# A change to a kernel

A Trainium2 kernel in raw Bass. Each change is traced through the code before it is run; then its result is given, and at the end why.

## The inputs

From the reference program:

~~~python
D_MODEL = 1024
BATCH = 1
SEQ = 1024
DEPTH = 1
DEC_BATCH = 8
DEC_SEQ = 1
PAST_LEN = 8192
PAGE_SIZE = 128
N_META = 16
RET_HEADS = 4
RET_HEAD_DIM = 128
RET_W = RET_HEADS * RET_HEAD_DIM
CONV_CH = D_MODEL - RET_W
CONV_WIDTH = 31
CHUNK = 128
ROPE_BASE = 10000.0
D_FF = ((8 * D_MODEL // 3 + 255) // 256) * 256
IN_COLS = 4 * RET_W + 2 * CONV_CH
EPS = 1e-6
kernel_name = "hymba_retnet_conformer_decode_step"
_drawn_inputs = setup_inputs
def setup_inputs(seed: int = 0) -> dict:
    key = jax.random.key(seed)
    ks = jax.random.split(key, 20)
    f32 = jnp.float32
    nrm = lambda k, shape, s: jax.random.normal(k, shape, f32) * s
    gain = lambda k: 1.0 + nrm(k, (DEPTH, D_MODEL), 0.05)
    return {
        "x_prompt": nrm(ks[0], (BATCH, SEQ, D_MODEL), 1.0),
        "x_sample": nrm(ks[1], (DEC_BATCH, DEC_SEQ, D_MODEL), 1.0),
        "state_ret": nrm(ks[2], (DEPTH, DEC_BATCH, RET_HEADS, RET_HEAD_DIM, RET_HEAD_DIM), 0.1),
        "state_conv": nrm(ks[3], (DEPTH, DEC_BATCH, CONV_WIDTH - 1, CONV_CH), 0.5),
        "meta_tokens": nrm(ks[4], (N_META, D_MODEL), 1.0),
        "norm_mix_pre": gain(ks[5]),
        "norm_mix_post": gain(ks[6]),
        "norm_ffn_pre": gain(ks[7]),
        "norm_ffn_post": gain(ks[8]),
        "w_in": nrm(ks[9], (DEPTH, D_MODEL, IN_COLS), D_MODEL ** -0.5),
        "conv_w": nrm(ks[10], (DEPTH, CONV_WIDTH, CONV_CH), CONV_WIDTH ** -0.5),
        "conv_b": nrm(ks[11], (DEPTH, CONV_CH), 0.02),
        "conv_ln_g": 1.0 + nrm(ks[12], (DEPTH, CONV_CH), 0.05),
        "conv_ln_b": nrm(ks[13], (DEPTH, CONV_CH), 0.02),
        "w_out": nrm(ks[14], (DEPTH, RET_W + CONV_CH, D_MODEL), (RET_W + CONV_CH) ** -0.5),
        "w_ffn_in": nrm(ks[15], (DEPTH, D_MODEL, 2 * D_FF), D_MODEL ** -0.5),
        "w_ffn_out": nrm(ks[16], (DEPTH, D_FF, D_MODEL), D_FF ** -0.5),
    }
def setup_inputs(seed=0):
    import zlib
    import numpy as np
    out = dict(_drawn_inputs(seed))
    spreads = {}
    factors = {'conv_ln_b': 4.899}
    for name, (base, spread) in spreads.items():
        noise = np.random.default_rng([zlib.crc32(name.encode()), seed]).standard_normal(out[name].shape)
        drawn = base * np.exp(spread * noise) if base else spread * noise
        out[name] = __import__('jax').numpy.asarray(drawn.astype(out[name].dtype))
    for name, factor in factors.items():
        out[name] = (out[name] * factor).astype(out[name].dtype)
    return out
~~~

## The kernel

This version passes the check below. Parts that the changes do not touch are left out, as marked.

~~~python
from contextlib import ExitStack
import concourse.bass as bass
from concourse import mybir
ALU = mybir.AluOpType
ACT = mybir.ActivationFunctionType
AX_X = mybir.AxisListType.X
F32 = mybir.dt.float32
F32R = mybir.dt.float32r
P = 128
D = 1024
SEQ = 1024
META = 16
NS = 8
H = 4
DH = 128
RW = H * DH
CC = D - RW
CT = CC // P
CW = 31
DFF = 2816
KT = D // P
EPS = 1e-6
PAST = 8192
ROPE_BASE = 10000.0
T_IN = META + SEQ + NS
T_OUT = SEQ + NS
TILES = SEQ // P
IN_CHUNKS = [(0, 350), (350, 350), (700, T_IN - 700)]
OC = T_OUT // 3
OUT_CHUNKS = [(i * OC, OC) for i in range(3)]
# ... lines 31 to 33 left out
SLOTS = 4
FRAW = 3
FSLOTS = 6
N_IN = 24
N_OUT = 8
# ... lines 39 to 45 stand in the diff
def gammas():
    return [1.0 - 2.0 ** (-5.0 - h) for h in range(H)]
def build(nc, x_prompt, x_sample, state_ret, state_conv, meta, n_mix_pre, n_mix_post, n_ffn_pre,
# ... lines 49 to 52 left out
    with ctx:
        def at(name, shape, off, dt=F32):
            return nc.alloc_sbuf_tensor_at(name, shape, dt, offset=off)
        def sem(name):
            return ctx.enter_context(nc.semaphore(name))
        A = (nc.sbuf_base + 31) // 32 * 32
        half_in, half_out = KT * T_IN * 4, KT * T_OUT * 4
        B = A + 2 * half_in
        C = B + 2 * half_in
# ... lines 62 to 65 left out
        mix_hi = at("mix_hi", [P, KT, T_OUT], A, F32R)
        mix_lo = at("mix_lo", [P, KT, T_OUT], A + half_out, F32R)
# ... lines 68 to 73 left out
        tile_b = T_IN * 4
        qT = at("qT", [P, H, T_IN], B)
        kT = at("kT", [P, H, T_IN], B + 4 * tile_b)
        vT = at("vT", [P, H, T_IN], B + 8 * tile_b)
        gT = at("gT", [P, H, T_IN], B + 12 * tile_b)
        rope = at("rope", [P, 2, T_IN], B + 12 * tile_b)
        swp = at("swp", [P, 2, 350], B + 14 * tile_b)
        rc = at("rc", [P, 2, 350], B + 15 * tile_b)
        junk0 = at("junk0", [P, D], B + 15 * tile_b)
        mixT = at("mixT", [P, KT, T_OUT], B)
        xf_hi = at("xf_hi", [P, KT, T_OUT], B, F32R)
        xf_lo = at("xf_lo", [P, KT, T_OUT], B + half_out, F32R)
        g_last = at("g_last", [P, D], B)
        o_last = at("o_last", [P, 9, D], B + 4096)
        raw = at("raw", [P, SLOTS, D], C)
        state_sb = at("state_sb", [P, H, NS, DH], C)
        w_hi = at("w_hi", [P, SLOTS, D], C + SLOTS * 4096, F32R)
        w_lo = at("w_lo", [P, SLOTS, D], C + SLOTS * 4096 + SLOTS * 4096, F32R)
# ... lines 92 to 118 left out
        ys = at("ys", [P, CT, NS], small + 1152)
        ysc = at("ysc", [P, CT, NS], small + 1280)
        st = at("st", [P, 160], small + 1408)
        nhalf = at("nhalf", [P, H], small + 2048)
        osT = at("osT", [P, H, NS], small + 2080)
        ost = at("ost", [H * NS, DH], small + 2208)
        h = [at(f"h{t}", [P, D], DD + 4096 * t if t < 5 else h_late + 4096 * (t - 5)) for t in range(9)]
        ident = t_sm[:, 0:P]
        last_u = R[0:CW - 1, 1].rearrange("p a n -> p (a n)")
        new_u = sqj[0:NS, :, :].rearrange("p a n -> p (a n)")
        ps = ctx.enter_context(nc.psum_tensor("ps", [P, 8, 512], F32))
        ps2 = ps[:, :, :].rearrange("p (a b) n -> p a (b n)", b=2)
# ... lines 131 to 137 left out
        s_whi, s_wlo = sem("w_hi_done"), sem("w_lo_done")
        s_job = sem("in_job_done")
# ... lines 140 to 146 left out
        s_vTt, s_S, s_vtok, s_ktok, s_st, s_O, s_kv, s_R, s_sq, s_red, s_ovar, s_orstd, s_on, s_oT, s_ret, s_rhi, s_rlo = (
            sem(n) for n in ("v_transposed", "scores_done", "v_tok_done", "k_tok_done", "scores_masked", "o_done",
                             "kv_done", "R_done", "o_squared", "o_sumsq", "o_var", "o_rstd", "o_normed",
                             "oT_done", "ret_out", "ret_hi", "ret_lo"))
        s_kcol, s_sgam, s_vb, s_vbd = (sem(n) for n in (
            "k_sample_scaled", "state_decayed", "v_sample_spread", "state_updated"))
        s_rp, s_cpout, s_csout = sem("ret_prompt_out"), sem("conv_prompt_out"), sem("conv_sample_out")
# ... lines 154 to 162 stand in the diff
        s_gains = sem("gains_in")
        s_h_in = [sem(f"h_in{t}") for t in range(9)]
        s_mT, s_mss, s_mvar, s_mr, s_mg, s_h, s_hss, s_hvar, s_hr, s_hs, s_hT, s_fhi, s_flo = (sem(n) for n in (
            "mix_transposed", "mix_sumsq", "mix_var", "mix_rstd", "mix_scaled", "h_done", "h_sumsq", "h_var",
            "h_rstd", "h_scaled", "h_transposed", "xf_hi_done", "xf_lo_done"))
        fraw_in = [sem(f"ffn_raw_in{r}") for r in range(FRAW)]
        f_whi, f_wlo = sem("ffn_w_hi"), sem("ffn_w_lo")
        s_gate, s_up, s_silu, s_prod, s_ahi, s_alo, s_down, s_acc, s_accz = (sem(n) for n in (
# ... lines 171 to 174 left out
        s_yout = sem("y_out")
        block = ctx.enter_context(nc.Block())
        CREDIT_AB = 6
        def in_bank(r, c):
            return (r % 2) * 3 + c
        def three_pass(out, hi, lo, mhi, mlo, first, last):
            nc.tensor.matmul(out, hi, mhi, start=first, stop=False)
# ... lines 182 to 188 stand in the diff
            return META + NS if t == 0 else P
        @block.sync
        def _(sp):
# ... lines 192 to 214 left out
            with sp.Fori(2, 6) as g:
                for r in range(SLOTS):
                    sp.wait_ge(s_wlo, SLOTS * g + r + 1)
                    sp.dma_start(raw[:, r, :].rearrange("p (k n) -> p k n", k=KT),
                                 w_in_v[:, :, bass.ds((g - 2) * RW + r * P, P)]).then_inc(raw_in[r], 16)
            sp.wait_ge(s_wlo, SLOTS + N_IN)
            for i in range(H):
                sp.dma_start(state_sb[:, i], state_ret[0, :, i].rearrange("b d e -> d b e")).then_inc(s_state[i], 16)
            sp.wait_ge(s_smc, 2)
            sp.dma_start(conv_prompt[0, 0], last_u).then_inc(s_cpout, 16)
# ... lines 225 to 241 stand in the diff
            sp.dma_start(gain_fp[:, :], n_ffn_pre[0:1, :].to_broadcast([P, D])).then_inc(s_gains, 16)
            for t in range(5):
                sp.dma_start(h[t][:, :], x_prompt[0, t * P:(t + 1) * P, :]).then_inc(s_h_in[t], 16)
            sp.wait_ge(s_wlo, SLOTS + N_IN + N_OUT)
            with sp.Fori(0, NG) as g:
                for r in range(FSLOTS):
                    sp.wait_ge(f_wlo, FSLOTS * g + r + 1)
                    if r < 4:
                        src = w_gu_v[:, :, bass.ds(g * (2 * P) + (r // 2) * P + (r % 2) * DFF, P)]
                        dst = f_raw[:, r % FRAW, :].rearrange("p (k n) -> p k n", k=KT)
                    else:
                        src = w_ffn_out[0, bass.ds(g * (2 * P) + (r - 4) * P, P), :]
                        dst = f_raw[:, r % FRAW, :]
                    sp.dma_start(dst, src).then_inc(fraw_in[r % FRAW], 16)
            sp.wait_ge(s_up, 6 * NG)
            sp.dma_start(g_last[:, :], n_ffn_post[0:1, :].to_broadcast([P, D])).then_inc(s_glast, 16)
            for t in range(9):
                c0, n = OUT_TILES[t]
                sp.wait_ge(s_y, t + 1)
# ... lines 261 to 267 stand in the diff
        def _(pool):
            g = nc.gpsimd
            def power(dst, src, wait, count, done):
                pool.wait_ge(wait, count)
                g.tensor_tensor(dst, src, nhalf[0:src.shape[0], 0:src.shape[1]], ALU.pow).then_inc(done, 1)
# ... lines 273 to 288 left out
            for j in range(24):
# ... lines 290 to 294 left out
                g.tensor_tensor(sw, sw, rope[:, 1, c0:c0 + n], ALU.mult).then_inc(s_sws, 1)
                pool.wait_ge(s_sws, j + 1)
                pool.wait_ge(s_t1, CREDIT_AB + j + 1)
                g.tensor_tensor(dst, rc[:, j % 2, 0:n], sw, ALU.add).then_inc(s_rot, 1)
                if j % 2:
                    pool_tap(18 + j // 2)
            pool_tap(CW - 1)
            def ln_power(n):
# ... lines 303 to 333 stand in the diff
            def h_power(t):
                n = OUT_TILES[t][1]
                power(st[0:n, 141 + t:142 + t], st[0:n, 132 + t:133 + t], s_hvar, t + 1, s_hr)
# ... lines 337 to 367 left out
        def _(act):
# ... lines 369 to 377 left out
            def x_square(t):
# ... lines 379 to 382 left out
                s.activation(junk0[0:n, :], x_st[0:n, t, :], ACT.Square,
                             accum_out=st[0:n, t:t + 1]).then_inc(s_ss, 1)
            def x_hi(t):
                act.wait_ge(s_xT, t + 1)
                src = ps2[:, t % 4, :].rearrange("p (k n) -> p k n", k=KT)
# ... lines 388 to 390 left out
                else:
                    c0 = META + (t - 1) * P
                    s.copy(xn_hi[:, :, c0:c0 + P], src).then_inc(s_xhi, 1)
            def w_split_hi(n):
                act.wait_ge(raw_in[n % SLOTS], 16 * (n // SLOTS + 1))
                m = n - SLOTS
                if 0 <= m < N_IN - SLOTS:
                    act.wait_ge(s_job, 3 * (m + 1))
# ... lines 399 to 405 stand in the diff
            for t in range(9):
                if t + 2 < 9:
# ... lines 408 to 410 left out
            s.copy(cw[:, :, :], ps[:, 2, 0:CT * (CW + 3)].rearrange("p (a n) -> p a n", a=CT)).then_inc(s_cw, 1)
            for n in range(LEADS):
                w_split_hi(n)
            def tap_product(k):
                w = CW - 1 - k
                win = u[:, 0, META + w:META + w + SEQ]
                if k == 0:
                    act.wait_ge(s_glu, 3)
                    s.activation(cacc[:, 1, :], win, ACT.Identity, bias=cw[:, 0, CW:CW + 1],
                                 scale=cw[:, 0, w:w + 1]).then_inc(s_pprod, 1)
# ... lines 421 to 426 left out
            for un in range(N_IN - SLOTS):
# ... lines 428 to 431 left out
                for c, (c0, n) in enumerate(IN_CHUNKS):
# ... lines 433 to 435 left out
                    src = ps[:, in_bank(un, c), 0:n]
# ... lines 437 to 467 left out
            s.copy(last_u, ps[0:CW - 1, 4, :]).then_inc(s_smc, 1)
            s.copy(new_u, ps[0:NS, 5, :]).then_inc(s_smc, 1)
            s.copy(v_s[:, :, :], ps[0:NS, 2, :].rearrange("p (a n) -> p a n", a=H)).then_inc(s_vs, 1)
            s.copy(ST[0:META, 0], ps[0:META, 0, :].rearrange("p (a n) -> p a n", a=H)).then_inc(s_vm, 1)
            def v_tok(n):
                c0 = META + n * P
# ... lines 474 to 482 stand in the diff
                act.wait_ge(s_nm, n + 1)
                if n >= 2:
# ... lines 485 to 488 left out
                s.activation(yn[0:m, n % 2, :], ps[0:m, y_bank(n), :], ACT.Identity,
                             bias=st[0:m, q + 2:q + 3], scale=st[0:m, q + 1:q + 2]).then_inc(s_yn, 1)
            def y_silu(n):
                m = P if n < TILES else NS
                c0 = META + n * P
                act.wait_ge(s_ynT, n + 1)
                for ct in range(CT):
                    dst = u[:, ct, c0:c0 + P] if n < TILES else ys[:, ct, :]
                    s.activation(dst, ps[:, 7, ct * P:ct * P + m], ACT.Silu,
                                 bias=cw[:, ct, CW + 2:CW + 3], scale=cw[:, ct, CW + 1:CW + 2]).then_inc(s_cs, 1)
            g_silu(1)
            v_tok(0)
            for n in range(TILES):
# ... lines 502 to 509 left out
                    act.wait_ge(s_csout, 32)
                if n >= 1:
# ... lines 512 to 557 stand in the diff
                act.dma_start(h[t][0:n, :], src).then_inc(s_h_in[t], 16)
            def mix_sum(t):
                n = OUT_TILES[t][1]
# ... lines 561 to 565 left out
                s.activation(sq3[0:n, :], ps2[0:n, t % 2, :], ACT.Square,
                             accum_out=st[0:n, 96 + t:97 + t]).then_inc(s_mss, 1)
            def h_sum(t):
# ... lines 569 to 575 left out
                s.activation(sq3[0:n, :], h[t][0:n, :], ACT.Square,
                             accum_out=st[0:n, 123 + t:124 + t]).then_inc(s_hss, 1)
            def xf_split_hi(t):
                c0, n = OUT_TILES[t]
                act.wait_ge(s_hT, t + 1)
                s.copy(xf_hi[:, :, c0:c0 + n],
                       ps2[:, 2 + t % 2, :].rearrange("p (k n) -> p k n", k=KT)[:, :, 0:n]).then_inc(s_fhi, 1)
            act.wait_ge(s_wlo, SLOTS + N_IN + N_OUT)
            for step in range(9 + 4):
                if step < 9:
                    mix_sum(step)
                if 2 <= step < 9 + 2:
# ... lines 588 to 590 left out
            def ffn_hi(slot, raw_slot, count):
                act.wait_ge(fraw_in[raw_slot], count)
                dst = w_hi[:, slot, :] if slot < SLOTS else fx_hi[:, slot - SLOTS, :]
                s.copy(dst, f_raw[:, raw_slot, :]).then_inc(f_whi, 1)
            def ffn_group(i, last):
                for r in (4, 5):
                    act.wait_ge(s_down, 24 * i + 24)
                    act.wait_ge(s_flo, 9)
                    ffn_hi(r, r % FRAW, 32 * i + 32)
                for j in range(6):
                    f, c = divmod(j, 3)
                    c0, n = OUT_CHUNKS[c]
# ... lines 603 to 606 left out
                    s.copy(act_hi[:, f, c0:c0 + n], prod[:, j % 2, :]).then_inc(s_ahi, 1)
# ... lines 608 to 614 left out
            for t in range(9):
                c0, n = OUT_TILES[t]
                act.wait_ge(s_fT, t + 1)
                s.activation(ps2[0:n, 2 + t % 2, :], ps2[0:n, t % 2, :], ACT.Square,
                             accum_out=st[0:n, 86 + 3 * (t % 2):87 + 3 * (t % 2)]).then_inc(s_fss, 1)
        @block.vector
        def _(dve):
# ... lines 622 to 652 left out
            def w_split_lo(n):
                dve.wait_ge(s_whi, n + 1)
                v.tensor_tensor(w_lo[:, n % SLOTS, :], raw[:, n % SLOTS, :],
                                w_hi[:, n % SLOTS, :].bitcast(F32), ALU.subtract).then_inc(s_wlo, 1)
# ... lines 657 to 755 left out
            def k_tok(n):
                c0 = META + n * P
                v.tensor_tensor(kT[:, :, c0:c0 + P], ps[:, 1, :].rearrange("p (a n) -> p a n", a=H),
                                t_sm[:, C_DECEND:C_DECEND + H].unsqueeze(2).to_broadcast([P, H, DH]),
                                ALU.mult).then_inc(s_ktok, 1)
            def ret_out(n):
                c0 = META + n * P
                dve.wait_ge(s_oT, n + 1)
                dve.wait_ge(s_vg, CREDIT_AB + 12 + (4 if c0 + P <= IN_CHUNKS[1][0] else 8 if c0 + P <= IN_CHUNKS[2][0] else 12))
# ... lines 765 to 771 stand in the diff
            def ln_stats(n):
                m = P if n < TILES else NS
                dve.wait_ge(s_yT, n + 1)
                v.bn_stats(st[0:m, 72:78], ps[0:m, y_bank(n), :]).then_inc(s_bn, 1)
                dve.wait_ge(s_bn, n + 1)
                v.bn_aggr(st[0:m, 78:80], st[0:m, 72:78]).then_inc(s_bna, 1)
# ... lines 778 to 781 left out
                v.tensor_scalar(st[0:m, q:q + 1], st[0:m, 79:80], 1.0, EPS, ALU.mult, ALU.add).then_inc(s_lvar, 1)
            def ln_shift(n):
                m = P if n < TILES else NS
                q = 80 + 3 * (n % 2)
# ... lines 786 to 797 stand in the diff
            k_tok(0)
            gam = gammas()
            for n in range(TILES):
                if n + 1 < TILES:
# ... lines 802 to 814 left out
                for hh in range(H):
                    ins = v.scalar_tensor_tensor(out=R[:, (n + 1) % 2, hh, :], in0=R[:, n % 2, hh, :],
                                                 scalar=gam[hh] ** P, in1=ps[:, 4, hh * DH:(hh + 1) * DH],
                                                 op0=ALU.mult, op1=ALU.add)
                ins.then_inc(s_R, 1)
                dve.wait_ge(s_orstd, n + 1)
                c0 = META + n * P
# ... lines 822 to 831 stand in the diff
                if n >= 1:
# ... lines 833 to 860 stand in the diff
                            ALU.subtract).then_inc(s_oslo, 1)
            def f_split_lo(slot, raw_slot, count):
                dve.wait_ge(f_whi, count)
                hi = w_hi[:, slot, :] if slot < SLOTS else fx_hi[:, slot - SLOTS, :]
                lo = w_lo[:, slot, :] if slot < SLOTS else fx_lo[:, slot - SLOTS, :]
                v.tensor_tensor(lo, f_raw[:, raw_slot, :], hi.bitcast(F32), ALU.subtract).then_inc(f_wlo, 1)
# ... lines 867 to 884 left out
            def h_var(t):
                n = OUT_TILES[t][1]
                dve.wait_ge(s_hss, t + 1)
                v.tensor_scalar(st[0:n, 132 + t:133 + t], st[0:n, 123 + t:124 + t], 1.0 / D, EPS,
                                ALU.mult, ALU.add).then_inc(s_hvar, 1)
            def h_scale(t):
# ... lines 891 to 894 left out
                v.scalar_tensor_tensor(out=h_sc[0:n, t % 3, :], in0=h[t][0:n, :],
                                       scalar=st[0:n, 141 + t:142 + t], in1=gain_fp[0:n, :],
                                       op0=ALU.mult, op1=ALU.mult).then_inc(s_hs, 1)
            def xf_split_lo(t):
                c0, n = OUT_TILES[t]
                dve.wait_ge(s_fhi, t + 1)
                v.tensor_tensor(xf_lo[:, :, c0:c0 + n],
                                ps2[:, 2 + t % 2, :].rearrange("p (k n) -> p k n", k=KT)[:, :, 0:n],
                                xf_hi[:, :, c0:c0 + n].bitcast(F32), ALU.subtract).then_inc(s_flo, 1)
            for step in range(9 + 4):
                if 1 <= step < 9 + 1:
                    mix_scale(step - 1)
                if 3 <= step < 9 + 3:
# ... lines 908 to 952 left out
        def _(pe):
            mm = nc.tensor.matmul
            tr = pe.transpose
# ... lines 956 to 977 left out
            def unit(r, c, c0, n, mhi, mlo):
                out = ps[:, in_bank(r, c), 0:n]
                for k in range(KT):
# ... lines 981 to 996 stand in the diff
            project(4, 5, (s_t1, 24), s_vg, IN_CHUNKS, xn_hi, xn_lo, s_job)
            def g_job(j):
                r, (c0, n) = j % H, IN_CHUNKS[j // H]
                if j < H:
                    pe.wait_ge(s_wlo, SLOTS + N_IN - SLOTS + r + 1)
                if j >= 1:
                    pe.wait_ge(s_vg, CREDIT_AB + 12 + j)
# ... lines 1004 to 1064 left out
            def y_tok(n):
# ... lines 1066 to 1076 left out
                for ct in range(CT):
                    src = u[:, ct, META + n * P:META + (n + 1) * P] if n < TILES else ys[:, ct, :]
                    ins = tr(ps[0:m, y_bank(n), ct * P:(ct + 1) * P], src, ident)
                ins.then_inc(s_yT, 1)
            def y_back(n):
                m = P if n < TILES else NS
# ... lines 1083 to 1103 stand in the diff
            kv(ST[:, 1], ST[:, 0], META)
            load_chunk(0)
            for n in range(TILES):
                c = slice(META + n * P, META + (n + 1) * P)
                if n + 1 < TILES:
# ... lines 1109 to 1118 stand in the diff
                    v_spread(2 * n - 2)
                pe.wait_ge(s_st, n + 1)
                pe.wait_ge(s_vtok, n + 1)
                pe.wait_ge(s_R, n + 1)
# ... lines 1123 to 1129 stand in the diff
                    ins = mm(out, qT[:, hh, c], R[:, n % 2, hh, :], start=False, stop=True)
                ins.then_inc(s_O, 1)
# ... lines 1132 to 1139 stand in the diff
                    v_spread(2 * n - 1)
# ... lines 1141 to 1164 stand in the diff
                if t >= 2:
                    pe.wait_ge(s_mg, t - 1)
                for k in range(KT):
                    ins = tr(ps2[0:n, t % 2, k * P:(k + 1) * P], mixT[:, k, c0:c0 + n], ident)
                ins.then_inc(s_mT, 1)
            for step in range(9 + 3):
                if step < 9:
                    mix_back(step)
                t = step - 3
                if t >= 0:
                    c0, n = OUT_TILES[t]
                    pe.wait_ge(s_hs, t + 1)
                    if t >= 2:
                        pe.wait_ge(s_flo, t - 1)
                    for k in range(KT):
                        ins = tr(ps2[:, 2 + t % 2, k * P:k * P + n], h_sc[0:n, t % 3, k * P:(k + 1) * P],
                                 ident[0:n, 0:n])
                    ins.then_inc(s_hT, 1)
            pe.wait_ge(s_flo, 9)
            def ffn_group(i):
                for j in range(6):
                    f, c = divmod(j, 3)
                    c0, n = OUT_CHUNKS[c]
                    pe.wait_ge(f_wlo, FSLOTS * i + FRAW + 2 * f + 2)
                    pe.wait_ge(s_prod, 6 * i + j + 1)
                    for bank, slot, done in ((j % 2, 2 * f, s_gate), (2 + j % 2, 2 * f + 1, s_up)):
                        for k in range(KT):
                            ins = three_pass(ps[:, bank, 0:n], w_hi[:, slot, k * P:(k + 1) * P],
                                             w_lo[:, slot, k * P:(k + 1) * P], xf_hi[:, k, c0:c0 + n],
                                             xf_lo[:, k, c0:c0 + n], k == 0, k == KT - 1)
                        ins.then_inc(done, 1)
                pe.wait_ge(f_wlo, FSLOTS * i + FRAW + FSLOTS)
                for j in range(24):
                    c, m = divmod(j, KT)
                    c0, n = OUT_CHUNKS[c]
# ... lines 1200 to 1218 left out
def tables():
# ... lines 1220 to 1223 left out
    scale = float(DH) ** -0.5
# ... lines 1225 to 1259 left out
~~~

## The check

Each version is built for the chip and then run in the instruction-level simulator with its race detector on. The run must end, and the outputs must be finite and agree with the reference within bounds. A version can fail by a data race, a semaphore race, a deadlock, NaN or inf, wrong values, a read of memory that it has not written, or a refusal by the build. The simulator fills memory that was never written with NaN and refuses most reads of bytes that still belong to an earlier tile.

## Change 1, to the kernel above

~~~diff
--- before.py
+++ after.py
@@ -39,7 +39,7 @@
 TAPS = (CT - 1) * CW
 OUT_TILES = [(i * P, P) for i in range(TILES)] + [(SEQ, NS)]
 LN_STEPS = [(0,), (1,), (2,), (3,), (4,), (5,), (6, 7), (8,)]
-RET_SPLITS = [(0, 4), (4, 6), (6, TILES)]
+PAIRS = [(0, 2), (2, 4), (4, 6), (6, TILES)]
 LEADS = 2
 C_DECEND, C_DECMETA, C_EPS = 128, 132, 136
 N_TAB = 140
@@ -154,9 +154,10 @@
         s_yT, s_bn, s_bna, s_lvar, s_lrstd, s_nm, s_yn, s_ynT, s_cs, s_chi, s_clo = (sem(n) for n in (
             "y_transposed", "bn_stats_done", "bn_aggr_done", "ln_var", "ln_rstd", "ln_shift", "y_normed",
             "yn_transposed", "conv_out", "conv_hi", "conv_lo"))
+        s_rsout = [sem(f"ret_sample_out{i}") for i in range(H)]
         s_state = [sem(f"state_in{i}") for i in range(H)]
-        s_rsout, s_os, s_osc, s_osT, s_ossq, s_osvar, s_osr, s_osn, s_osb, s_osg, s_oshi, s_oslo = (
-            sem(n) for n in ("ret_sample_out", "os_done", "os_copied",
+        s_os, s_osc, s_osT, s_ossq, s_osvar, s_osr, s_osn, s_osb, s_osg, s_oshi, s_oslo = (
+            sem(n) for n in ("os_done", "os_copied",
                              "os_transposed", "os_sumsq", "os_var", "os_rstd", "os_normed", "os_back", "os_gated",
                              "os_hi", "os_lo"))
         s_wojob, s_wo = sem("out_job_done"), sem("out_evacuated")
@@ -182,7 +183,7 @@
             nc.tensor.matmul(out, lo, mhi, start=False, stop=False)
             return nc.tensor.matmul(out, hi, mlo, start=False, stop=last)
         def o_bank(n):
-            return 3 + 2 * (n % 2)
+            return 3 + 2 * (n % 2) if n < 4 else 3
         def y_bank(t):
             return 7 if t < 5 else 6
         def rows_of(t):
@@ -225,17 +226,17 @@
             sp.dma_start(conv_sample[0, :, CW - 2, :], new_u).then_inc(s_csout, 16)
             sp.wait_ge(s_vbd, NS)
             for i in range(H):
-                sp.dma_start(ret_sample[0, :, i].rearrange("b d e -> d b e"), state_sb[:, i]).then_inc(s_rsout, 16)
-            sp.wait_ge(s_rsout, H * 16)
-            sp.wait_ge(s_os, 1)
+                sp.dma_start(ret_sample[0, :, i].rearrange("b d e -> d b e"), state_sb[:, i]).then_inc(s_rsout[i], 16)
             for r in range(SLOTS):
+                sp.wait_ge(s_rsout[r], 16)
+                sp.wait_ge(s_os, r + 1)
                 load_unit(r, w_out_v[:, :, r * P:(r + 1) * P], N_IN + r + 1)
             sp.wait_ge(s_R, TILES + 1)
             sp.dma_start(ret_prompt[0, 0].rearrange("h d e -> d h e"), R[:, TILES % 2]).then_inc(s_rp, 16)
             for r in range(SLOTS):
                 load_unit(r, w_out_v[:, :, (SLOTS + r) * P:(SLOTS + r + 1) * P], N_IN + SLOTS + r + 1)
-            sp.wait_ge(s_clo, TILES + 1)
-            sp.wait_ge(s_rlo, len(RET_SPLITS))
+            sp.wait_ge(s_clo, len(PAIRS) + 1)
+            sp.wait_ge(s_rlo, len(PAIRS))
             sp.wait_ge(s_oslo, 1)
             sp.wait_ge(s_rp, 16)
             sp.dma_start(gain_mp[:, :], n_mix_post[0:1, :].to_broadcast([P, D])).then_inc(s_gains, 16)
@@ -261,7 +262,8 @@
                 dst = y_prompt[0, c0:c0 + n, :] if t < TILES else y_sample[:, 0, :]
                 sp.dma_start(dst, o_last[0:n, t, :]).then_inc(s_yout, 16)
             sp.wait_ge(s_yout, 9 * 16)
-            sp.wait_ge(s_rsout, H * 16)
+            for i in range(H):
+                sp.wait_ge(s_rsout[i], 16)
             sp.wait_ge(s_cpout, 16)
             sp.wait_ge(s_csout, 32)
         @block.gpsimd
@@ -303,31 +305,25 @@
                 m = P if n < TILES else NS
                 q = 80 + 3 * (n % 2)
                 power(st[0:m, q + 1:q + 2], st[0:m, q:q + 1], s_lvar, n + 1, s_lrstd)
-            def conv_hi(n):
-                c0, m = OUT_TILES[n]
-                pool.wait_ge(s_cs, CT * (n + 1))
-                src = u[:, :, META + c0:META + c0 + P] if n < TILES else ys[:, :, :]
-                g.tensor_copy(mix_hi[:, H:KT, c0:c0 + m], src).then_inc(s_chi, 1)
+            def conv_lo(i):
+                pool.wait_ge(s_chi, i + 1)
+                c = slice(PAIRS[i][0] * P, PAIRS[i][1] * P) if i < len(PAIRS) else slice(SEQ, T_OUT)
+                src = u[:, :, META + c.start:META + c.stop] if i < len(PAIRS) else ys[:, :, :]
+                g.tensor_tensor(mix_lo[:, H:KT, c], src, mix_hi[:, H:KT, c].bitcast(F32),
+                                ALU.subtract).then_inc(s_clo, 1)
             gam = gammas()
             for hh in range(H):
                 pool.wait_ge(s_state[hh], 16)
                 g.tensor_scalar(state_sb[:, hh], state_sb[:, hh], gam[hh], None, ALU.mult).then_inc(s_sgam, 1)
-            conv_hi_steps = {5: (0, 1), 6: (2, 3, 4), 7: (5, 6)}
             for n in range(TILES):
                 power(st[:, 32:36], st[:, 28:32], s_ovar, n + 1, s_orstd)
-                if n == 7:
-                    power(st[0:H * NS, 61:62], st[0:H * NS, 60:61], s_osvar, 1, s_osr)
-                if n == 5:
-                    pool.wait_ge(s_job, 3 * N_IN)
-                for i, t in enumerate(LN_STEPS[n]):
+                for t in LN_STEPS[n]:
                     ln_power(t)
-                    if n == 6 and i == 0:
-                        conv_hi(2)
-                for t in conv_hi_steps.get(n, ()):
-                    if not (n == 6 and t == 2):
-                        conv_hi(t)
-            conv_hi(7)
-            conv_hi(8)
+                if n >= 5:
+                    conv_lo(n - 5)
+            conv_lo(3)
+            power(st[0:H * NS, 61:62], st[0:H * NS, 60:61], s_osvar, 1, s_osr)
+            conv_lo(4)
             def mix_power(t):
                 n = OUT_TILES[t][1]
                 power(st[0:n, 114 + t:115 + t], st[0:n, 105 + t:106 + t], s_mvar, t + 1, s_mr)
@@ -399,7 +395,7 @@
                 if N_IN - SLOTS <= m < N_IN:
                     act.wait_ge(s_job, 3 * N_IN - SLOTS + m - (N_IN - SLOTS) + 1)
                 elif m >= N_IN:
-                    act.wait_ge(s_wojob, 3 * (m - N_IN + 1))
+                    act.wait_ge(s_wojob, 2 * SLOTS + m - N_IN + 1)
                 s.copy(w_hi[:, n % SLOTS, :], raw[:, n % SLOTS, :]).then_inc(s_whi, 1)
             x_square(0)
             x_square(1)
@@ -474,9 +470,20 @@
                 act.wait_ge(s_vTt, n + 1)
                 s.copy(vT[:, :, c0:c0 + P], ps[:, 0, :].rearrange("p (a n) -> p a n", a=H)).then_inc(s_vtok, 1)
             def ret_hi(i):
-                a, b = RET_SPLITS[i]
+                a, b = PAIRS[i]
                 act.wait_ge(s_ret, b)
                 s.copy(mix_hi[:, 0:H, a * P:b * P], gT[:, :, META + a * P:META + b * P]).then_inc(s_rhi, 1)
+            def conv_hi(i):
+                c = slice(PAIRS[i][0] * P, PAIRS[i][1] * P) if i < len(PAIRS) else slice(SEQ, T_OUT)
+                if i == 0:
+                    act.wait_ge(s_job, 3 * N_IN)
+                act.wait_ge(s_cs, CT * (PAIRS[i][1] if i < len(PAIRS) else TILES + 1))
+                src = u[:, :, META + c.start:META + c.stop] if i < len(PAIRS) else ys[:, :, :]
+                s.copy(mix_hi[:, H:KT, c], src).then_inc(s_chi, 1)
+            def wo_evac(i):
+                c0, w = OUT_CHUNKS[i // SLOTS]
+                act.wait_ge(s_wojob, i + 1)
+                s.copy(mixT[:, i % SLOTS, c0:c0 + w], ps[:, 2 * (i % 2), 0:w]).then_inc(s_wo, 1)
             def y_norm(n):
                 m = P if n < TILES else NS
                 q = 80 + 3 * (n % 2)
@@ -512,46 +519,56 @@
                     act.wait_ge(s_red, n)
                 s.activation(sqj[:, :, :], ps[:, o_bank(n), :].rearrange("p (a n) -> p a n", a=H),
                              ACT.Square).then_inc(s_sq, 1)
-                if n == 5:
-                    act.wait_ge(s_os, 1)
-                    s.copy(osT[:, :, :], ps[:, 7, 0:H * NS].rearrange("p (a n) -> p a n", a=H)).then_inc(s_osc, 1)
-                if n == 7:
-                    act.wait_ge(s_osT, 1)
-                    s.activation(ost[:, :], ps[0:H * NS, 0, 0:P], ACT.Square,
-                                 accum_out=st[0:H * NS, 59:60]).then_inc(s_ossq, 1)
                 y_norm(LN_STEPS[n][0])
                 if n < 5:
                     g_silu(2 * n + 3)
                 if n == 5:
+                    conv_hi(0)
                     ret_hi(0)
                 if n == 6:
+                    conv_hi(1)
                     y_silu(6)
                     y_norm(7)
+                    ret_hi(1)
                     w_split_hi(N_IN)
-                if n == 7:
-                    act.wait_ge(s_osr, 1)
-                    s.activation(ost[:, :], ps[0:H * NS, 0, 0:P], ACT.Copy,
-                                 scale=st[0:H * NS, 61:62]).then_inc(s_osn, 1)
-                    ret_hi(1)
-                    w_split_hi(N_IN + 1)
-                    y_silu(8)
+            conv_hi(2)
+            w_split_hi(N_IN + 1)
+            wo_evac(0)
+            y_silu(8)
             ret_hi(2)
             w_split_hi(N_IN + 2)
+            wo_evac(1)
+            act.wait_ge(s_os, H)
+            s.copy(osT[:, :, :], ps[:, 5, 0:H * NS].rearrange("p (a n) -> p a n", a=H)).then_inc(s_osc, 1)
             w_split_hi(N_IN + 3)
+            wo_evac(2)
+            conv_hi(3)
+            conv_hi(4)
+            act.wait_ge(s_osT, 1)
+            s.activation(ost[:, :], ps[0:H * NS, 5, P:2 * P], ACT.Square,
+                         accum_out=st[0:H * NS, 59:60]).then_inc(s_ossq, 1)
+            wo_evac(3)
+            ret_hi(3)
+            act.wait_ge(s_osr, 1)
+            s.activation(ost[:, :], ps[0:H * NS, 5, P:2 * P], ACT.Copy,
+                         scale=st[0:H * NS, 61:62]).then_inc(s_osn, 1)
+            wo_evac(4)
+            wo_evac(5)
             act.wait_ge(s_osg, 1)
             s.copy(mix_hi[:, 0:H, SEQ:T_OUT], osT[:, :, :]).then_inc(s_oshi, 1)
             def f_split_hi_first(r):
                 act.wait_ge(fraw_in[r % FRAW], 16 * (r // FRAW + 1))
                 act.wait_ge(s_wojob, 3 * (N_OUT - SLOTS + r + 1))
                 s.copy(w_hi[:, r, :], f_raw[:, r % FRAW, :]).then_inc(f_whi, 1)
-            for m in range(N_OUT):
+            for i in range(6, 3 * SLOTS):
+                wo_evac(i)
+                if i >= 2 * SLOTS:
+                    w_split_hi(N_IN + i - SLOTS)
+            for m in range(SLOTS, N_OUT):
                 for c, (c0, w) in enumerate(OUT_CHUNKS):
                     act.wait_ge(s_wojob, 3 * m + c + 1)
                     s.copy(mixT[:, m, c0:c0 + w], ps[:, in_bank(m, c), 0:w]).then_inc(s_wo, 1)
-                if m + SLOTS < N_OUT:
-                    w_split_hi(N_IN + SLOTS + m)
-                else:
-                    f_split_hi_first(m + SLOTS - N_OUT)
+                f_split_hi_first(m + SLOTS - N_OUT)
             for t in range(5, 9):
                 c0, n = OUT_TILES[t]
                 src = x_prompt[0, c0:c0 + n, :] if t < TILES else x_sample[:, 0, :]
@@ -765,7 +782,7 @@
                 gg = gT[:, :, c0:c0 + P]
                 v.tensor_tensor(gg, ps[:, 1, :].rearrange("p (a n) -> p a n", a=H), gg, ALU.mult).then_inc(s_ret, 1)
             def ret_lo(i):
-                a, b = RET_SPLITS[i]
+                a, b = PAIRS[i]
                 dve.wait_ge(s_rhi, i + 1)
                 v.tensor_tensor(mix_lo[:, 0:H, a * P:b * P], gT[:, :, META + a * P:META + b * P],
                                 mix_hi[:, 0:H, a * P:b * P].bitcast(F32), ALU.subtract).then_inc(s_rlo, 1)
@@ -786,12 +803,6 @@
                 dve.wait_ge(s_lrstd, n + 1)
                 v.tensor_scalar(st[0:m, q + 2:q + 3], st[0:m, 78:79], st[0:m, q + 1:q + 2], -1.0,
                                 ALU.mult, ALU.mult).then_inc(s_nm, 1)
-            def conv_lo(n):
-                dve.wait_ge(s_chi, n + 1)
-                c0, m = OUT_TILES[n]
-                src = u[:, :, META + c0:META + c0 + P] if n < TILES else ys[:, :, :]
-                v.tensor_tensor(mix_lo[:, H:KT, c0:c0 + m], src, mix_hi[:, H:KT, c0:c0 + m].bitcast(F32),
-                                ALU.subtract).then_inc(s_clo, 1)
             dve.wait_ge(s_kv, 1)
             v.tensor_copy(R[:, 0], ps[:, 4, :].rearrange("p (a n) -> p a n", a=H)).then_inc(s_R, 1)
             mask_scores(0)
@@ -822,10 +833,6 @@
                 v.tensor_tensor(qT[:, :, c0:c0 + P], ps[:, o_bank(n), :].rearrange("p (a n) -> p a n", a=H),
                                 st[:, 32:36].unsqueeze(2).to_broadcast([P, H, DH]), ALU.mult).then_inc(s_on, 1)
                 ln_stats(LN_STEPS[n][0])
-                if n == 7:
-                    dve.wait_ge(s_ossq, 1)
-                    v.tensor_scalar(st[0:H * NS, 60:61], st[0:H * NS, 59:60], 1.0 / DH, EPS,
-                                    ALU.mult, ALU.add).then_inc(s_osvar, 1)
                 ln_shift(LN_STEPS[n][0])
                 if 1 <= n < 5:
                     state_update(2 * n - 1)
@@ -833,28 +840,22 @@
                     ret_out(n - 1)
                 if n == 5:
                     ret_lo(0)
-                    conv_lo(0)
                 if n == 6:
                     ln_stats(7)
-                    conv_lo(1)
                     ln_shift(7)
-                    conv_lo(2)
+                    ret_lo(1)
                     w_split_lo(N_IN)
-                if n == 7:
-                    conv_lo(3)
-                    conv_lo(4)
-                    ret_lo(1)
-                    w_split_lo(N_IN + 1)
-            conv_lo(5)
-            ret_out(TILES - 1)
+            w_split_lo(N_IN + 1)
             ret_lo(2)
             w_split_lo(N_IN + 2)
-            conv_lo(6)
+            ret_out(TILES - 1)
             w_split_lo(N_IN + 3)
-            conv_lo(7)
-            conv_lo(8)
+            dve.wait_ge(s_ossq, 1)
+            v.tensor_scalar(st[0:H * NS, 60:61], st[0:H * NS, 59:60], 1.0 / DH, EPS,
+                            ALU.mult, ALU.add).then_inc(s_osvar, 1)
+            ret_lo(3)
             dve.wait_ge(s_osb, 1)
-            v.tensor_tensor(osT[:, :, :], ps[:, 0, 2 * P:2 * P + H * NS].rearrange("p (a n) -> p a n", a=H),
+            v.tensor_tensor(osT[:, :, :], ps[:, 5, 2 * P:2 * P + H * NS].rearrange("p (a n) -> p a n", a=H),
                             gT[:, :, META + SEQ:T_IN], ALU.mult).then_inc(s_osg, 1)
             dve.wait_ge(s_oshi, 1)
             v.tensor_tensor(mix_lo[:, 0:H, SEQ:T_OUT], osT[:, :, :], mix_hi[:, 0:H, SEQ:T_OUT].bitcast(F32),
@@ -981,16 +982,14 @@
                     ins = three_pass(out, w_hi[:, r, k * P:(k + 1) * P], w_lo[:, r, k * P:(k + 1) * P],
                                      mhi[:, k, c0:c0 + n], mlo[:, k, c0:c0 + n], k == 0, k == KT - 1)
                 return ins
-            def project(g0, g1, before, credit, chunks, mhi, mlo, done, ready=None):
+            def project(g0, g1, before, credit, chunks, mhi, mlo, done, credit0=0):
                 with pe.Fori(g0, g1) as g:
                     for r in range(SLOTS):
                         pe.wait_ge(s_wlo, SLOTS * g + SLOTS + r + 1)
                         for c, (c0, n) in enumerate(chunks):
-                            if r == 0 and ready is not None:
-                                ready(c)
                             if r < 2 and before is not None:
                                 pe.wait_ge(before[0], before[1] + 3 * r + c + 1)
-                            pe.wait_ge(credit, 3 * (SLOTS * (g - g0) + r) + c + 1)
+                            pe.wait_ge(credit, 3 * (SLOTS * (g - g0) + r) + c + 1 + credit0)
                             unit(r, c, c0, n, mhi, mlo).then_inc(done, 1)
             project(0, 2, None, s_ab, IN_CHUNKS, xn_hi, xn_lo, s_job)
             project(2, 4, (s_ab, 24), s_t1, IN_CHUNKS, xn_hi, xn_lo, s_job)
@@ -1083,21 +1082,41 @@
                 pe.wait_ge(s_yn, n + 1)
                 if 1 <= n < 5:
                     pe.wait_ge(s_vbd, 2 * n)
-                elif n == 5:
-                    pe.wait_ge(s_osc, 1)
-                elif n > 5:
+                elif n >= 5:
                     pe.wait_ge(s_cs, CT * n)
                 for ct in range(CT):
                     ins = tr(ps[:, 7, ct * P:ct * P + m], yn[0:m, n % 2, ct * P:(ct + 1) * P], ident[0:m, 0:m])
                 ins.then_inc(s_ynT, 1)
-            def sample_o():
-                pe.wait_ge(s_vbd, NS)
-                pe.wait_ge(s_cs, CT * 5)
-                for hh in range(H):
-                    for b in range(NS):
-                        ins = mm(ps[:, 7, hh * NS + b:hh * NS + b + 1], state_sb[:, hh, b, :],
-                                 qT[:, hh, META + SEQ + b:META + SEQ + b + 1], start=True, stop=True)
+            def sample_o(hh):
+                if hh == 0:
+                    pe.wait_ge(s_vbd, NS)
+                    pe.wait_ge(s_on, 4)
+                for b in range(NS):
+                    ins = mm(ps[:, 5, hh * NS + b:hh * NS + b + 1], state_sb[:, hh, b, :],
+                             qT[:, hh, META + SEQ + b:META + SEQ + b + 1], start=True, stop=True)
                 ins.then_inc(s_os, 1)
+            def out_job(i):
+                c, r = divmod(i, SLOTS)
+                c0, n = OUT_CHUNKS[c]
+                if c == 0:
+                    pe.wait_ge(s_wlo, SLOTS + N_IN + r + 1)
+                if i == 0:
+                    pe.wait_ge(s_vtok, TILES)
+                elif i == 1:
+                    pe.wait_ge(s_st, TILES)
+                else:
+                    pe.wait_ge(s_wo, CREDIT_AB + i - 1)
+                if r == 0:
+                    last = (2, 3, 4)[c]
+                    pe.wait_ge(s_clo, last + (c == 2))
+                    pe.wait_ge(s_rlo, last)
+                    if c == 2:
+                        pe.wait_ge(s_oslo, 1)
+                for k in range(KT):
+                    ins = three_pass(ps[:, 2 * (i % 2), 0:n], w_hi[:, r, k * P:(k + 1) * P],
+                                     w_lo[:, r, k * P:(k + 1) * P], mix_hi[:, k, c0:c0 + n],
+                                     mix_lo[:, k, c0:c0 + n], k == 0, k == KT - 1)
+                ins.then_inc(s_wojob, 1)
             pe.wait_ge(s_km, 1)
             pe.wait_ge(s_vm, 1)
             pe.wait_ge(s_smc, 2)
@@ -1109,10 +1128,10 @@
                     load_chunk(n + 1)
                 if n >= 1:
                     y_back(LN_STEPS[n][0] - 1)
+                if n == 6:
+                    sample_o(2)
                 if n == 7:
-                    pe.wait_ge(s_osc, 1)
-                    pe.wait_ge(s_vtok, TILES)
-                    tr(ps[0:H * NS, 0, 0:P], osT[:, :, :].rearrange("p a n -> p (a n)"), ident).then_inc(s_osT, 1)
+                    out_job(0)
                 if n < 5:
                     g_job(2 * n + 2)
                 if 1 <= n < 5:
@@ -1123,7 +1142,7 @@
                 if n == 0:
                     pe.wait_ge(s_smc, 2)
                 if n >= 2:
-                    pe.wait_ge(s_on, n - 1)
+                    pe.wait_ge(s_on, n - 1 if n < 5 else n)
                 for hh in range(H):
                     out = ps[:, o_bank(n), hh * DH:(hh + 1) * DH]
                     mm(out, ST[:, n % 2, hh, :], vT[:, hh, c], start=True, stop=False)
@@ -1132,8 +1151,10 @@
                 pe.wait_ge(s_ktok, n + 1)
                 kv(kT[:, :, c], vT[:, :, c], P)
                 if n == 5:
-                    sample_o()
+                    sample_o(0)
                 y_tok(LN_STEPS[n][0])
+                if n == 5:
+                    sample_o(1)
                 if n < 5:
                     g_job(2 * n + 3)
                 if 1 <= n < 5:
@@ -1141,24 +1162,23 @@
                 if n >= 1:
                     o_back(n - 1)
                 if n == 6:
+                    sample_o(3)
                     y_back(6)
                     y_tok(7)
+            out_job(1)
             y_back(8)
+            out_job(2)
             o_back(TILES - 1)
+            pe.wait_ge(s_osc, 1)
+            tr(ps[0:H * NS, 5, P:2 * P], osT[:, :, :].rearrange("p a n -> p (a n)"), ident).then_inc(s_osT, 1)
+            out_job(3)
+            out_job(4)
             pe.wait_ge(s_osn, 1)
-            tr(ps[:, 0, 2 * P:2 * P + H * NS], ost[:, :], ident[0:H * NS, 0:H * NS]).then_inc(s_osb, 1)
-            def mix_ready(c):
-                last = -(-(OUT_CHUNKS[c][0] + OUT_CHUNKS[c][1]) // P)
-                pe.wait_ge(s_clo, last)
-                pe.wait_ge(s_rlo, sum(a < min(last, TILES) for a, _ in RET_SPLITS))
-                if c == 0:
-                    pe.wait_ge(s_R, TILES + 1)
-                    pe.wait_ge(s_osg, 1)
-                if c == 1:
-                    pe.wait_ge(s_ret, TILES)
-                if c == 2:
-                    pe.wait_ge(s_oslo, 1)
-            project(6, 8, None, s_wo, OUT_CHUNKS, mix_hi, mix_lo, s_wojob, mix_ready)
+            tr(ps[:, 5, 2 * P:2 * P + H * NS], ost[:, :], ident[0:H * NS, 0:H * NS]).then_inc(s_osb, 1)
+            for i in range(5, 3 * SLOTS):
+                out_job(i)
+            pe.wait_ge(s_wo, CREDIT_AB + 3 * SLOTS)
+            project(7, 8, None, s_wo, OUT_CHUNKS, mix_hi, mix_lo, s_wojob, 3 * SLOTS)
             pe.wait_ge(s_wo, CREDIT_AB + 3 * N_OUT)
             def mix_back(t):
                 c0, n = OUT_TILES[t]
~~~

### Trace

1. The diff, in order.
- Constants: `PAIRS` (four pairs of tiles) replaces `RET_SPLITS`.
- Semaphores: `s_rsout` becomes four semaphores, one per head.
- `o_bank`: banks 3/5 for n < 4, then 3 only.
- Sync queue: `w_out` loads gated per slot by `s_rsout[r]` and `s_os` r+1; new `s_clo` and `s_rlo` counts; final `s_rsout` waits.
- Pool: `conv_hi` leaves, `conv_lo` arrives; the `s_osr` power moves.
- Scalar: `w_split_hi` threshold; new `conv_hi`, `wo_evac` (banks 0/2 into `mixT`); sample steps move to bank 5 and to the tail.
- Vector: `conv_lo` leaves; tail reordered; `osT` read from bank 5.
- Tensor: `project` loses `ready` and gains `credit0`; `sample_o(hh)` in bank 5; `out_job(i)` in banks 0/2; reordered tail; `project(7, 8)`.

2. Column coverage. `OC` = 1032/3 = 344. Chunk 0 (0..343) needs pairs 0 and 1; chunk 1 (344..687) pairs 1 and 2; chunk 2 (688..1031) pairs 2, 3 and the sample rows. `last = (2, 3, 4)[c]`, `s_clo` 5 and `s_oslo` 1 for c = 2 cover them.

3. Slot reuse. `raw` and `state_sb` both start at C; a head is 8*128*4 = 4096 bytes, exactly a raw slot. Slot r is reloaded after `s_rsout[r]` 16 (store read it) and `s_os` r+1 (`sample_o(r)` read it). For n = 28, m = 24, `w_split_hi` waits `s_wojob` 9; slot 0 is last used by `out_job(8)`, the ninth increment. For n = 31 it waits 12, `out_job(11)`. Both match. `f_split_hi_first(0)` waits 15, and `project(7, 8)` unit r = 0 brings the count to 12+3. Closed.

4. Banks 3 and 5. At n = 4 bank 3 was last used by n = 2, and the wait is `s_on` 3; at n = 5 it was used by n = 4 and the wait is `s_on` 5. Bank 5's last o is n = 3; `sample_o(0)` waits `s_on` 4. Each sample matmul is a single start/stop, so the Trainium skill's rule that a first matmul clears written bits, not data, across the bank does no harm. `osT` is read after `s_os` 4; later transposes wait `s_osc` and `s_osn`. Closed.

5. Banks 0 and 2, and the removed `mix_ready` waits. `out_job(0)` waits `s_vtok` 8, `out_job(1)` waits `s_st` 8, and job i waits evacuation i-2 by `CREDIT_AB + i - 1`. For `project(7, 8)`: bank 1 needs `s_ret` 8, which `s_rlo` 4 implies through `ret_hi(3)`. Bank 4 needs `s_R` 9, which the sync queue awaits before loading the second four units. Bank 5 is closed by `s_oslo`. These close.

6. Deadlock in the new tail? Scalar runs `conv_hi(2)`, split 25, evac 0, `y_silu(8)`, `ret_hi(2)`, split 26, evac 1, `osc`, split 27, evac 2. Tensor runs job 1, `y_back(8)`, job 2, `o_back(7)`, the `osT` transpose, job 3. Job 1 needs split 25; job 2 needs split 26 and evac 0; `ret_out(7)` on Vector follows split 26 and precedes split 27; job 3 needs split 27 and evac 1. `s_ossq` follows `s_osT`; `s_osr` needs only `s_chi` 4 before it on Pool. Job 8 waits `s_oslo`, whose `s_oshi` is issued after evac 5. No cycle appears in the printed lines.

7. Where does the early evacuation write? `s.copy(mixT[:, i % SLOTS, c0:c0 + w], ps[:, 2 * (i % 2), 0:w])`. `mixT` is at B with row stride 1032*4 = 4128; `qT` is also at B with row stride 1048*4 = 4192. Earlier, evacuation came after the whole retention tail; now it begins within it. Is `qT` dead?
- evac 0 writes bytes 0..1375: `qT` head 0, columns 0..343, tiles 0 to 2 only. Those tiles were transposed back long before.
- evac 1 writes bytes 4128..5503: head 0 columns 1032..1047 and head 1 columns 0..327.
- evac 2 writes bytes 8256..9631: head 1 begins at 4192, so columns 1016..1047, then head 2 columns 0..311.

8. Tile 7 occupies columns 16+896 = 912 to 1039. The Vector line `v.tensor_tensor(qT[:, :, c0:c0 + P], ps[:, o_bank(n), :]... ).then_inc(s_on, 1)` leaves the normalised o of tile 7 there. Its consumer is `o_back(TILES - 1)`. The body of `o_back` is left out; the printed chain is `s_on` ("o_normed") into `qT`, then "oT_done", then `ret_out` reading bank 1, so its source is the `qT` tile. Thus evac 1 overwrites columns 1032..1039 of head 0, and evac 2 columns 1016..1039 of head 1.

9. Is that write ordered after `o_back(7)`? Evac 1 waits only `s_wojob` 2, raised by `out_job(1)`. Tensor then issues `y_back(8)`, `out_job(2)` and only then `o_back(TILES - 1)`. Other Scalar waits in the tail before evac 1 are `s_cs` 24, `s_wojob` 1, `s_ynT` 9 (`y_back(8)`), `s_ret` 6 (tiles 0 to 5), `s_job` and `raw_in`. None needs `s_oT` 8 or `s_ret` 8. In the other direction, `out_job(2)` waits `CREDIT_AB + 1`, evac 0 only, so `o_back(7)` does not wait for evac 1 either. Read and write are unordered both ways. Evac 2 waits `s_wojob` 3, raised by `out_job(2)`, again issued before `o_back(7)`; likewise unordered.

10. Could the write against Vector's own write of tile 7 be a second fault? `out_job(1)` needs `s_wlo` 30, which is split 25, issued on Vector after that write; Vector is strict FIFO in the Trainium skill. That pair closes. The sample columns 1040..1047 are read by `sample_o`, on Tensor before `out_job(1)`, whose matmuls complete in program order; closed. Evac 3 needs `s_wojob` 4, raised by `out_job(3)` after `o_back(7)`; closed.

11. Pool `conv_lo` has only SBUF operands; it reads `mix_hi` after `s_chi`, written behind the `s_job` 72 wait. Closed.

12. Weighing: one fault stands, Scalar's `wo_evac(1)` and `wo_evac(2)` writing `mixT` over `qT` bytes that `o_back(7)` still has to read. It holds on every schedule as an unordered pair. In likely timing the write lands first, during `out_job(2)`, and would also corrupt tile 7's retention values, but the race detector should meet the pair before any comparison of outputs. The only reserve is the unprinted body of `o_back`. Forecast: a data race.

Verdict before the run: it fails with a data race (chance of passing: 6 in 100).

### Result

The version failed with a data race.

~~~text
RaceCondition: Single-core race (core 0)
READ(qT_58) without proper synchronization with prior op WRITE(mixT_66) which is Activation instruction #257, but this READ is only synchronized with Activation instructions through #256.
Prior Instruction I-1315 : ACT TensorCopy wait:S[out_job_done]>=2 out=[dt.float32@mixT_66_set+1032:[[8256, 128], [1, 344]]] in=[dt.float32@ps_set+1024:[[4096, 128], [1, 344]]]  update:S[out_evacuated]++1
Current Instruction I-4776 :  PE Matmult wait:S[ret_out]>=7 out=[dt.float32@ps_set+512:[[4096, 128], [1, 128]]] in=[dt.float32@t_sm_99_set:[[140, 128], [1, 128]], dt.float32@qT_58_set+912:[[4192, 128], [1, 128]]] start_tensor_calc=True stop_tensor_calc=True is_transpose=True tile_size=(128, 128) tile_position=(0, 0) 
~~~

## Trying a fix

Step 9 found it: Activation #257, waiting `out_job_done` 2, is `wo_evac(1)` writing `mixT` from +1032; the PE transpose reading `qT` from +912 is `o_back(7)`. The detector synchronises that read only through #256. `wo_evac(2)` shares the fault; one Scalar wait for the eighth `s_oT` covers both.

~~~diff
--- before.py
+++ after.py
@@ -538,4 +538,5 @@
             ret_hi(2)
             w_split_hi(N_IN + 2)
+            act.wait_ge(s_oT, TILES)
             wo_evac(1)
             act.wait_ge(s_os, H)
~~~

The wait puts `wo_evac(1)` and every later evacuation behind `o_back(7)`, whose count `ret_out(7)` already awaits as `s_oT` 8. The risk is a deadlock, but `out_job(2)` before it needs only evacuation 0 and split 26, both issued earlier on Scalar, and the `ret_out` 7 it awaits comes from Vector's loop. A second fault in the new tail, hidden until now, is the main reserve; the printed counts show none. Chance of passing: 86 in 100.

The patched version passed the check.

The run confirms that Scalar's wait for `s_oT` 8 clears the check, without the deadlock the forecast weighed; the patched version was not run on a chip. It is a cure: the missing order now exists, and the change stays whole. It gives up the overlap of `wo_evac(1)` with `out_job(2)` and `o_back(7)`. The same wait covers `wo_evac(2)`, though no run tested that pair alone.

## Why change 1 failed

The deciding rule is from the code: `mixT` and `qT` both start at B, so a write to their shared bytes must be ordered after the last read: the wait before it, on the same engine or through a chain of waits, must cover an increment raised once that read is done. In the older kernel `project(6, 8, ...)` stood after `o_back(TILES - 1)`, so the count that the evacuations awaited implied that the read was done.

The Trainium skill's architecture page says engines run unsynchronized except through semaphores, so a chip can be harmed too: a write landing first spoils tile 7's retention values.

The trace in hindsight. Steps 7 to 9 decided it, and they hold. Step 8 rested on the left-out body of `o_back`; the message's transpose of `qT` settles that doubt.

The second overlap, evacuation 2 on head 1 columns 1016 to 1039 (`qT` elements 2064 to 2087), is not named by the message: by the printed lines a race as well, but not run alone. In the patched version it comes after the same wait on Scalar. Step 12's guess that the write lands first agrees with the message listing it as prior in the simulator; that does not fix the order on a chip.

To carry over. When a change moves evacuations earlier, map each destination's bytes onto the buffers that share any of them and find the last access to those bytes on every engine. Then check that a wait at or before the write on its own engine covers, directly or through other waits, an increment raised after that access, not merely near it.
